# A change to a kernel

A Trainium2 kernel in raw Bass. Each change is traced through the code before it is run; then its result is given, and at the end why.

## The inputs

From the reference program:

~~~python
D_MODEL = 1024
BATCH = 1
SEQ = 512
DEPTH = 2
DEC_BATCH = 8
DEC_SEQ = 16
PAST_LEN = 256
CHUNK = 64
Q_BLOCK = 128
N_A = DEPTH // 2
N_B = DEPTH - N_A
SB_HEADS = 16
SB_HEAD_DIM = D_MODEL // SB_HEADS
SB_WIDTH = SB_HEADS * SB_HEAD_DIM
DA_HEADS = 8
DA_HEAD_DIM = D_MODEL // (2 * DA_HEADS)
DA_V_DIM = 2 * DA_HEAD_DIM
DA_WIDTH = DA_HEADS * DA_V_DIM
DA_QK_WIDTH = DA_HEADS * 2 * DA_HEAD_DIM
ROT_DIM = DA_HEAD_DIM // 4
ROPE_THETA = 500000.0
NORM_EPS = 1e-6
MASK_VALUE = -1e30
kernel_name = "yoco_stickbreak_diffattn_stream_step"
_drawn_inputs = setup_inputs
def setup_inputs(seed: int = 0) -> dict:
    key = jax.random.key(seed)
    ks = jax.random.split(key, 32)
    f32 = jnp.float32
    D = D_MODEL
    sd = D ** -0.5
    def nrm(k, shape, s=1.0):
        return jax.random.normal(k, shape, f32) * s
    def gain(k, shape):
        return 1.0 + 0.05 * jax.random.normal(k, shape, f32)
    return {
        "x_prompt": nrm(ks[0], (BATCH, SEQ, D)),
        "x_sample": nrm(ks[1], (DEC_BATCH, DEC_SEQ, D)),
        "c_prompt": nrm(ks[2], (BATCH, D)),
        "c_sample": nrm(ks[3], (DEC_BATCH, D)),
        "cache_a_k": nrm(ks[4], (N_A, DEC_BATCH, PAST_LEN, SB_HEADS, SB_HEAD_DIM)),
        "cache_a_v": nrm(ks[5], (N_A, DEC_BATCH, PAST_LEN, SB_HEADS, SB_HEAD_DIM)),
        "cache_b_k": nrm(ks[6], (DEC_BATCH, PAST_LEN, DA_HEADS, 2, DA_HEAD_DIM)),
        "cache_b_v": nrm(ks[7], (DEC_BATCH, PAST_LEN, DA_HEADS, DA_V_DIM)),
        "ln_pre_a": gain(ks[8], (N_A, D)),
        "ln_post_a": gain(ks[9], (N_A, D)),
        "mod_w_a": nrm(ks[10], (N_A, D, 3 * D), sd),
        "mod_b_a": nrm(ks[11], (N_A, 3 * D), 0.02),
        "w_in_a": nrm(ks[12], (N_A, D, 4 * SB_WIDTH), sd),
        "w_out_a": nrm(ks[13], (N_A, SB_WIDTH, D), SB_WIDTH ** -0.5),
        "ln_kv": gain(ks[14], (D,)),
        "mod_w_kv": nrm(ks[15], (D, 2 * D), sd),
        "mod_b_kv": nrm(ks[16], (2 * D,), 0.02),
        "w_kv_b": nrm(ks[17], (D, DA_QK_WIDTH + DA_WIDTH), sd),
        "ln_pre_b": gain(ks[18], (N_B, D)),
        "ln_post_b": gain(ks[19], (N_B, D)),
        "mod_w_b": nrm(ks[20], (N_B, D, 3 * D), sd),
        "mod_b_b": nrm(ks[21], (N_B, 3 * D), 0.02),
        "w_in_b": nrm(ks[22], (N_B, D, DA_QK_WIDTH + DA_WIDTH), sd),
        "w_out_b": nrm(ks[23], (N_B, DA_WIDTH, D), DA_WIDTH ** -0.5),
        "lambda_q1": nrm(ks[24], (N_B, DA_HEAD_DIM), 0.1),
        "lambda_k1": nrm(ks[25], (N_B, DA_HEAD_DIM), 0.1),
        "lambda_q2": nrm(ks[26], (N_B, DA_HEAD_DIM), 0.1),
        "lambda_k2": nrm(ks[27], (N_B, DA_HEAD_DIM), 0.1),
        "subln_b": gain(ks[28], (N_B, DA_V_DIM)),
    }
def setup_inputs(seed=0):
    import zlib
    import numpy as np
    out = dict(_drawn_inputs(seed))
    spreads = {}
    factors = {'mod_b_kv': 2.701, 'lambda_q1': 5.746, 'lambda_k1': 8.0}
    for name, (base, spread) in spreads.items():
        noise = np.random.default_rng([zlib.crc32(name.encode()), seed]).standard_normal(out[name].shape)
        drawn = base * np.exp(spread * noise) if base else spread * noise
        out[name] = __import__('jax').numpy.asarray(drawn.astype(out[name].dtype))
    for name, factor in factors.items():
        out[name] = (out[name] * factor).astype(out[name].dtype)
    return out
~~~

## The kernel

This version passes the check below. Parts that the changes do not touch are left out, as marked.

~~~python
import math
from contextlib import ExitStack
import numpy as np
import concourse.bass as bass
from concourse import mybir
from concourse.alu_op_type import AluOpType as ALU
F32 = mybir.dt.float32
BF16 = mybir.dt.bfloat16
F32R = mybir.dt.float32r
ACT = mybir.ActivationFunctionType
AX = mybir.AxisListType
P = 128
D = 1024
KT = D // P
SEQ = 512
NT = SEQ // P
NSEQ = 8
NEW = 16
TT = NT + 1
TOK = TT * P
PAST = 256
PK = PAST // P
KEYS = PAST + NEW
PAIRS = 8
HD = 64
CHUNK = 64
NC = 512
ROWS = 1 + NSEQ
# ... lines 29 to 31 left out
ROT = HD // 4
HALF = ROT // 2
LAMBDA_INIT = 0.8 - 0.6 * math.exp(-0.3)
HEAD = 8
UNITS = [(h, i) for i in (3, 2, 1, 0) for h in (0, 1)]
KB = 256
C_ID, C_SEL, C_EXP, C_EXS, C_COS, C_SIN, C_M0, C_M1 = 0, 128, 137, 265, 393, 433, 473, 474
# ... lines 39 to 46 stand in the diff
        t[p % 32 == r, C_SEL + r] = 1.0
        t[(p % 32 == r) & (p < HD), C_SE2 + r] = 1.0
        t[(p % 32 == r) & (p >= HD), C_SE2 + ROWS + r] = 1.0
# ... lines 50 to 52 left out
    inv = np.float32(500000.0) ** (-np.arange(0, ROT, 2, dtype=np.float32) / np.float32(ROT))
    for i in range(TT):
        pos = (P * i + p) if i < NT else PAST + p % NEW
# ... lines 56 to 61 stand in the diff
    for g in range(2):
        t[p, C_PAIR + P * g + NEW * (4 * g + p // 32) + p % NEW] = 1.0
    return t
def mask_table():
    q, k = np.arange(P)[:, None], np.arange(P)[None, :]
    return np.concatenate([
        np.where(k < q, 0.0, NEG), np.where(k // HD <= q // HD, 0.0, NEG),
        np.where(np.arange(NEW)[None, :] < q % NEW, 0.0, NEG), np.eye(P)], axis=1).astype(np.float32)
def build(nc, i, o):
    ctx = ExitStack()
    with ctx:
        def sb(name, shape, dt=F32):
            return ctx.enter_context(nc.sbuf_tensor(name, shape, dt))
        def sem(name):
            return ctx.enter_context(nc.semaphore(name))
# ... lines 77 to 84 left out
        X, RA, RB, RC, RD, KN = (region(20) for _ in range(6))
        X_r, RA_r = (rounded[:, 20 * KB * n:20 * KB * (n + 1)] for n in range(2))
        WR, RH = region(16), region(5)
# ... lines 88 to 91 left out
        def sub(r, a, n):
            return r[:, int(a * KB):int(a * KB) + n]
# ... lines 94 to 107 left out
        mask_sb, mask_da = maskb[:, 0:P], maskb[:, P:2 * P]
        mask_new, identb = maskb[:, 2 * P:2 * P + NEW], maskb[:, 2 * P + NEW:]
# ... lines 110 to 113 left out
        small = sb("small", [P, 64])
# ... lines 115 to 122 left out
        NF = len(PIECES)
        X_ORDER = [NT] + list(range(NT))
        first = [cut(r, a, k=KT, n=2 * P * (k1 - k0)) for (r, a), (k0, k1) in
# ... lines 126 to 133 left out
        kT, qT, v, knat, qnat = feat(RA), feat(RB), tok(RC), tok(RD), tok(KN)
        gT = [feat(RD), feat(RC)]
        xh2, hkv32, hb32 = tok(RC), feat(RD), feat(RB)
        kbT, qbT, vb, kbn, qbn, obuf = feat(RA), feat(RB), tok(RD), tok(KN), tok(X), tok(X)
# ... lines 138 to 141 left out
        pr, wT = cut(KN, 0, b=2, c=2, n=NC), cut(KN, 8, b=2, n=NC)
# ... lines 143 to 155 left out
        vnewb = [qbT[:, 2 * b:2 * b + 2, 0:SEQ] for b in range(2)]
        ktcb = [cut(KN, 8.5 * b, k=PAIRS, n=KEYS) for b in range(2)]
        qbb = cut(KN, 17, k=PAIRS, n=32)
        WTW = P + NEW
# ... lines 160 to 166 stand in the diff
            "av": i["cache_a_v"].rearrange("a s (k p) (c h) d -> (a s) p k c (h d)", p=P, c=2),
            "bk": i["cache_b_k"].rearrange("s (k p) (a h) c d -> s p k a (h c d)", p=P, a=2),
# ... lines 169 to 191 left out
        chunks = [("aq", wa, 0), ("aq", wa, 1), ("ak", wa, 2), ("ak", wa, 3), ("av", wa, 4), ("av", wa, 5),
                  ("ya", woa, 0), ("ya", woa, 1),
                  ("bk", wkv, 0), ("bk", wkv, 1), ("bv", wkv, 2), ("bv", wkv, 3), ("bq", wb, 0), ("bq", wb, 1),
                  ("yb", wob, 0), ("yb", wob, 1)]
        SL = 4
# ... lines 197 to 204 stand in the diff
            return [NT] + list(range(NT)) if ci in (YA, YA + 1) else list(range(TT))
        def weight_slot(n):
# ... lines 207 to 209 left out
        for ci, (kind, _, _) in enumerate(chunks):
# ... lines 211 to 237 left out
        for ci in range(YA):
# ... lines 239 to 253 left out
        s_const, s_mask, s_c, s_vec, s_lam_in = (sem(n) for n in ("const_in", "mask_in", "c_in", "vectors_in", "lambda_in"))
        s_x = [sem(f"x_in{t}") for t in range(TT)]
        s_spread = sem("spread_rounded")
        s_maskb, s_silu_c, s_cz, s_lam, s_lamx = (sem(n) for n in (
            "masks_cast", "silu_c", "c_zeroed", "lambda_dots", "lambda_exp"))
        s_gb, s_first = sem("gate_vectors_in"), [sem(f"first_in{n}") for n in range(NF)]
        s_w, s_mw = [sem(f"weights_in{b}") for b in range(2)], [sem(f"mod_weights_in{b}") for b in range(2)]
        s_whi_k, s_wlo_k = sem("w_high_one_k"), sem("w_low_one_k")
        s_whi, s_wlo, s_wu = sem("w_high"), sem("w_low"), sem("w_slot_used")
        s_mu, s_macc, s_msum, s_mout, s_mdone = (sem(n) for n in (
            "mod_slot_used", "mod_first_summed", "mod_partial_read", "mod_out", "mod_read"))
        s_dve = sem("dve_chain")
        s_ss, s_sqrt, s_rstd, s_xh0, s_xh = (sem(n) for n in (
            "squares_summed", "sqrt_done", "rstd_ready", "normed_first", "normed_dve"))
        NORM_DVE = [NT] + list(range(NT))
        s_tr, s_trA, s_trV = sem("transposed"), sem("transposed_read_act"), sem("transposed_read_dve")
        s_pj, s_pjA, s_pjV = sem("projected"), sem("projected_read_act"), sem("projected_read_dve")
# ... lines 271 to 276 stand in the diff
        s_gact, s_gate = sem("gate_silu"), sem("gated")
        s_zero = sem("zeroed")
        a_gs, a_gg, s_gs = sem("a_gate_sigmoid"), sem("a_gate_silu"), sem("samples_gated")
        s_gw = [[sem(f"g_weights_in{l}{b}") for b in range(2)] for l in "ab"]
        s_ghi, s_glo, s_g, s_gr = ([sem(f"g_{n}_{l}") for l in "ab"] for n in ("w_high", "w_low", "projected", "read"))
        a_z, a_sig, a_ex, a_mul, a_t, a_at, a_av, a_or = (sem("a_" + n) for n in (
            "z_ready", "sigmoids", "scanned", "a_ready", "t_ready", "at_ready", "o_ready", "o_read"))
        c_kt, c_krA, c_krV, c_q, c_z, c_sig, c_ex, c_mul, c_t, c_at, c_av, c_or, c_ot, c_od = (sem("c_" + n) for n in (
            "k_transposed", "k_read_act", "k_read_dve", "q_staged", "z_ready", "sigmoids", "scanned",
            "a_ready", "t_ready", "at_ready", "o_ready", "o_read", "o_transposed", "o_done"))
        c_k, c_v, c_vn = ([sem(f"c_{n}_in{b}") for b in range(2)] for n in ("k", "v", "vnew"))
        b_s, b_mx, b_nb, b_p, b_rc, b_c1, b_w, b_t, b_wt, b_o, b_or = (sem("b_" + n) for n in (
            "s_ready", "max", "neg_max", "p_ready", "reciprocal", "coefficient", "w_ready", "t_ready",
            "wt_ready", "o_ready", "o_read"))
        (d_kt, d_krA, d_krV, d_q, d_s, d_mx, d_nb, d_p, d_rc, d_rs, d_cm, d_wt, d_wtr, d_o, d_or) = (
            sem("d_" + n) for n in ("k_transposed", "k_read_act", "k_read_dve", "q_staged", "s_ready",
                                    "max", "neg_max", "p_ready", "reciprocal", "row_scale", "combiner", "wt_ready",
                                    "wt_read", "o_ready", "o_read"))
        d_k, d_v, d_vn, d_out = ([sem(f"d_{n}{b}") for b in range(2)] for n in ("k_in", "v_in", "vnew_in", "o_out"))
        s_osq, s_oss, s_ov, s_osr, s_og, s_oin, s_out = (sem(n) for n in (
# ... lines 297 to 308 left out
        def wait_read(eng, ci, t):
            for e, v_ in freed[ci, t]:
                eng.wait_ge({"act": s_pjA, "dve": s_pjV}[e], v_)
        def wait_chunk_read(eng, ci):
            for t in (TT - 2, TT - 1):
                wait_read(eng, ci, t)
        ALL = [("s", 0), ("s", 1)] + [("p", k) for k in range(KT)]
        ENTRY = [("s", 0), ("s", 1), ("h", (0, 0)), ("h", (0, 1)), ("h", (0, 2)), ("h", (1, 0)), ("h", (1, 1)), ("h", (1, 2)),
                 ("h", (0, 3)), ("h", (1, 3))]
# ... lines 318 to 324 stand in the diff
        def piece_of(k):
# ... lines 326 to 332 stand in the diff
            tr_of[st] = []
            for g, grp in enumerate(groups):
                engines = ["dve"] if st == "og" or grp[0] == "q" else ["act"] if st in ("xa", "xb") else [("act", "dve")[g % 2]]
                tr_of[st].append((len(uses), grp))
                uses.append((engines, banks[g % len(banks)]))
# ... lines 338 to 342 left out
        def wait_group_read(eng, st, grp):
            wait_tr_read(eng, next(n for n, g in tr_of[st] if g == grp))
# ... lines 345 to 349 left out
        def tr_dst(dst, grp):
            kind, k = grp
# ... lines 352 to 362 left out
        beside = {}
        start_steps = {(1, 1): [("first", 2)], (1, 3): [("second", 2)], (1, 4): [("turn", 4), ("turn", 5)],
                       (2, 1): [("turn", 6)], (2, 3): [("first", 3)], (3, 0): [("second", 3)], (3, 1): [("turn", 7)],
                       (3, 2): [("turn", 8)], (4, 0): [("turn", 9), ("first", 4)], (4, 2): [("second", 4)],
                       (4, 3): [("turn", 10)], (5, 0): [("turn", 11)], (5, 3): [("turn", 12)]}
        for k, idx in ((0, 4), (0, 5), (1, 6), (1, 7), (3, 8), (3, 9)):
            beside.setdefault((YB, k), []).append(("og", idx))
        for idx in range(len(ALL)):
            beside.setdefault((A0 + 4, idx + 1) if idx < 7 else (A0 + 5, idx - 6), []).append(("ka", idx))
# ... lines 372 to 379 stand in the diff
        def split_ready(eng, name, k):
# ... lines 381 to 383 left out
            elif name == "ya":
# ... lines 385 to 390 left out
        def h_columns(name):
            return slice(0, SEQ if name in ("ya", "yb") else TOK)
        tr_out = {"ka": kT, "qa": qT, "kb": kbT, "q1b": qbT}
        def beside_slot(n):
            return [g for k in (2 * (n % SL), 2 * (n % SL) + 1) for g in beside.get((n // SL, k), []) if g[0] in tr_out]
        turned = [("k", 0, c) for c in range(4)]
        for s in range(NSEQ):
# ... lines 398 to 403 stand in the diff
        def bank_b(use):
# ... lines 405 to 407 left out
        def _(sp):
            sp.dma_start(cin, i["cT"]).then_inc(s_c, 16)
            sp.dma_start(const[:, 0:C_EXP], i["consts"][:, 0:C_EXP]).then_inc(s_const, 16)
# ... lines 411 to 448 left out
            sp.dma_start(const[:, C_EXP:C_N], i["consts"][:, C_EXP:C_N]).then_inc(s_const, 16)
# ... lines 450 to 466 left out
            def gates(l, slots, between):
                def one(p):
                    sp.dma_start(wraw[p % 2].rearrange("p (k n) -> p k n", k=KT), gcols[l][:, :, P * p:P * (p + 1)])\
# ... lines 470 to 477 stand in the diff
                    between(p)
# ... lines 479 to 518 left out
            for pos, t in enumerate(tiles(YA + 1)):
                if pos == 3:
                    load(SL * B0 + 2)
                    load(SL * B0 + 3)
                sp.wait_ge(s_x2, pos + 1)
# ... lines 524 to 529 stand in the diff
            def load_vb(s, b):
                sp.wait_ge(d_o, s + (HEAD - 1))
                for k in range(PK):
# ... lines 533 to 539 stand in the diff
                    sp.wait_ge(b_s, HEAD + NT * 4)
                    load_vb(0, 0)
            gates(1, SL * YB, early_b)
            sp.wait_ge(s_glo[1], HEAD + PAIRS)
            sp.dma_start(kcb[0], caches["bk"][0]).then_inc(d_k[0], 16)
            sp.wait_ge(b_s, HEAD + NT * PAIRS)
# ... lines 546 to 570 left out
        def _(pool):
            for s in (c_q, d_q):
                pool.sem_inc(s, HEAD)
            zeros = [0]
# ... lines 575 to 619 left out
        def _(act):
# ... lines 621 to 730 left out
            def read_group(stage, idx, dst):
                n, grp = tr_of[stage][idx]
                if "act" in uses[n][0]:
                    act.wait_ge(s_tr, n + 1)
                    nc.scalar.activation(tr_dst(dst, grp), tr_bank(n, grp), ACT.Copy).then_inc(s_trA, 1)
# ... lines 736 to 774 left out
            def read_g(l, p, half):
                act.wait_ge(s_g[l], p * 2 + (HEAD + half + 1))
                nc.scalar.activation(gT[l][:, p, 320 * half:320 * (half + 1)], ps[7][:, 0:320], ACT.Copy).then_inc(s_gr[l], 1)
# ... lines 778 to 827 left out
            def split_samples(src, ready):
                for j in range(2):
                    ready(j)
                    part = (slice(None), slice(4 * j, 4 * j + 4), slice(SEQ, TOK))
# ... lines 832 to 865 left out
            nc.scalar.activation(small[:, 2:4], small[:, 0:2], ACT.Exp).then_inc(s_lamx, 1)
            stream(B0, YB, SL, gates=1)
# ... lines 868 to 877 stand in the diff
                w = P * (NT - u)
# ... lines 879 to 881 left out
            def read_o(p, u):
                act.wait_ge(b_o, p * NT + (HEAD + u + 1))
                nc.scalar.activation(obuf[:, NT - 1 - u, bass.ts(p, P)], ps[6][:, 0:P], ACT.Copy,
                                     scale=small[:, 34 + 4 * u:35 + 4 * u]).then_inc(b_or, 1)
            def pair_b(p, b, more):
                for u in range(NT):
                    if u < NT - 1:
                        exps(p, u + 1)
                    elif more:
                        exps(p + 1, 0)
                    read_wt(p, u)
                    if u:
                        read_o(p, u - 1)
                    if u == 1:
# ... lines 896 to 914 stand in the diff
                    act.wait_ge(d_wt, s + HEAD)
                    nc.scalar.activation(spr[:, g, :], ps[2 + g][:, 0:KEYS], ACT.Exp, bias=small[:, 18 + g:19 + g],
                                         scale=SCALE, accum_out=small[:, 20 + g:21 + g]).then_inc(d_p, 1)
# ... lines 918 to 976 left out
        def _(dve):
            chain = [0]
            def link(ins):
                chain[0] += 1
                ins.then_inc(s_dve, 1)
                dve.wait_ge(s_dve, chain[0])
# ... lines 983 to 1147 left out
            def b_mods(s):
                if s % 2 == 0:
                    samples_mod(hb32, hb32, s // 2, 4).then_inc(s_hb, 1)
                for k in (2 * s, 2 * s + 1):
                    prompt_mod(hb32, hb32, k, slice(0, SEQ), 4).then_inc(s_hb, 1)
            def read(ci):
                kind, c = chunks[ci][0], chunks[ci][2]
# ... lines 1155 to 1163 left out
                for t in range(TT):
                    for e, v_ in freed[ci, t]:
# ... lines 1166 to 1173 stand in the diff
                    dve.wait_ge(s_tr, n + 1)
                    nc.vector.tensor_copy(tr_dst(dst, grp), tr_bank(n, grp)).then_inc(s_trV, 1)
            def g_low(l, p, b):
                dve.wait_ge(s_ghi[l], p + (HEAD + 1))
                nc.vector.tensor_tensor(whl[:, b, 1, :], wraw[b], whl[:, b, 0, :].bitcast(F32), ALU.subtract)\
                    .then_inc(s_glo[l], 1)
            def stream(c0, c1, split=1, ahead=0, gates=None):
                for n in range(SL * c0, SL * c1):
                    ci, s = divmod(n, SL)
                    if SL * c0 + split <= n + 1 < SL * c1 + ahead:
# ... lines 1184 to 1190 stand in the diff
                        g_low(gates, 0, 0)
                    if (n, 0) in task_at:
# ... lines 1193 to 1199 left out
                    if ci == B0 + 1:
                        b_mods(s)
# ... lines 1202 to 1207 stand in the diff
            def x_norm(pos):
                t = X_ORDER[pos]
# ... lines 1210 to 1246 left out
            dve.wait_ge(s_const, 32)
            dve.wait_ge(s_mask, 16)
            nc.vector.tensor_copy(spread, const[:, C_EXP:C_EXP + 2 * P]).then_inc(s_spread, 1)
            nc.vector.tensor_copy(maskb[:, :], maskf).then_inc(s_maskb, 1)
            dve.wait_ge(s_lam_in, 32)
# ... lines 1252 to 1261 stand in the diff
                x1, x2 = h4[:, :, :, 0:HALF], h4[:, :, :, HALF:ROT]
                cs, sn = (const[:, c_ + HALF * t0:c_ + HALF * t1].rearrange("p (t d) -> p t d", t=tt).unsqueeze(2)
                          .to_broadcast([P, tt, c, HALF]) for c_ in (C_COS, C_SIN))
                size = tt * c * HALF
                tm = [tmp[:, size * n_:size * (n_ + 1)].rearrange("p (t k d) -> p t k d", t=tt, k=c) for n_ in range(3)]
                nc.vector.tensor_tensor(tm[0], x1, cs, ALU.mult)
                nc.vector.tensor_tensor(tm[1], x2, sn, ALU.mult)
                link(nc.vector.tensor_tensor(tm[2], x1, sn, ALU.mult))
                link(nc.vector.tensor_tensor(x1, tm[0], tm[1], ALU.subtract))
                link(nc.vector.tensor_tensor(tm[0], x2, cs, ALU.mult))
                nc.vector.tensor_tensor(x2, tm[2], tm[0], ALU.add).then_inc(s_rot, 1)
# ... lines 1273 to 1281 left out
            def mul(p, u):
# ... lines 1283 to 1285 left out
                nc.vector.tensor_tensor(b, b, ex[:, u % 2, 0:w - 1], ALU.mult).then_inc(a_mul, 1)
# ... lines 1287 to 1337 left out
            def sample_low(src, n):
                for j in range(2):
                    dve.wait_ge(s_hhs, 2 * n + j + 1)
                    part = (slice(None), slice(4 * j, 4 * j + 4), slice(SEQ, TOK))
                    nc.vector.tensor_tensor(hlo[part], src[part], hhi[part].bitcast(F32), ALU.subtract).then_inc(s_hls, 1)
            def take_o(s):
                dve.wait_ge(c_ot, s + (HEAD + 1))
                for h in range(2):
                    rows = slice(HD * h, HD * (h + 1))
                    own = bank_a(("o", s, 0))[rows, 0:2 * P].rearrange("p (a n) -> p a n", a=PAIRS)[:, :, NEW * h:NEW * (h + 1)]
                    ins = nc.vector.tensor_copy(qT[rows, :, bass.ds(s * NEW + SEQ, NEW)], own)
# ... lines 1349 to 1369 left out
            dve.wait_ge(a_gg, HEAD + KT)
            for j in range(2):
                part = (slice(None), slice(4 * j, 4 * j + 4), slice(SEQ, TOK))
                nc.vector.tensor_tensor(qT[part], qT[part], gT[0][part], ALU.mult).then_inc(s_gs, 1)
# ... lines 1374 to 1379 left out
            link(nc.vector.tensor_scalar(neglam[:, :], small[:, 10:11], -LAMBDA_INIT, None, ALU.add))
            link(nc.vector.scalar_tensor_tensor(sgn[:, :], const[:, C_M1:C_M1 + 1], neglam[:, 0:1],
                                                const[:, C_M0:C_M0 + 1], ALU.mult, ALU.add))
            stream(B0, YB, SL, gates=1)
            dve.wait_ge(s_stored["bk"], 32)
# ... lines 1385 to 1396 stand in the diff
                l, r, c1 = 32 + 4 * u, 34 + 4 * u, 48 + u
                dve.wait_ge(b_p, p * (2 * NT) + (HEAD + 2 * u + 2))
                dve.wait_ge(b_or, p * NT + (HEAD + u + 1 - NT))
                nc.vector.reciprocal(small[:, r:r + 2], small[:, l:l + 2]).then_inc(b_rc, 1)
                dve.wait_ge(b_rc, p * NT + (HEAD + u + 1))
                nc.vector.scalar_tensor_tensor(small[:, c1:c1 + 1], small[:, l:l + 1], small[:, r + 1:r + 2], neglam[:, :],
                                               ALU.mult, ALU.mult).then_inc(b_c1, 1)
# ... lines 1404 to 1429 stand in the diff
                for g in range(2):
                    dve.wait_ge(d_s, s * 2 + (HEAD + g + 1))
                    nc.vector.tensor_reduce(small[:, 16 + g:17 + g], ps[2 + g][:, 0:KEYS], AX.X, ALU.max).then_inc(d_mx, 1)
                    dve.wait_ge(d_mx, s * 2 + (HEAD + g + 1))
                    nc.vector.tensor_scalar(small[:, 18 + g:19 + g], small[:, 16 + g:17 + g], -SCALE, None, ALU.mult)\
# ... lines 1435 to 1437 left out
                for g in range(2):
                    dve.wait_ge(d_p, s * 2 + (HEAD + g + 1))
                    nc.vector.reciprocal(small[:, 22 + g:23 + g], small[:, 20 + g:21 + g]).then_inc(d_rc, 1)
# ... lines 1441 to 1444 left out
                    nc.vector.tensor_scalar(cmat[:, g, :], const[:, C_PAIR + P * g:C_PAIR + P * (g + 1)],
                                            small[:, 24 + g:25 + g], None, ALU.mult).then_inc(d_cm, 1)
            def head_sums(t):
                dve.wait_ge(s_osq, t + (HEAD + 1))
                out = osum[:, bass.ts(t, PAIRS)]
                nc.vector.tensor_reduce(out, osq.rearrange("p c (h e) -> p c h e", e=P), AX.X, ALU.add).then_inc(s_oss, 1)
            def head_variance(c0, c1):
                dve.wait_ge(s_oss, HEAD + c1)
                c = slice(PAIRS * c0, PAIRS * c1)
                nc.vector.tensor_scalar(osum[:, c], osum[:, c], 1.0 / P, EPS, ALU.mult, ALU.add).then_inc(s_ov, 1)
# ... lines 1455 to 1458 left out
            def head_norm(t, a=0, b=2):
                half = PAIRS // 2
# ... lines 1461 to 1509 left out
        def _(pe):
# ... lines 1511 to 1565 left out
            def turn(stage, idx):
                src = tr_src[stage]
                n, (kind, k) = tr_of[stage][idx]
                same = [m for m in range(n) if uses[m][1] == uses[n][1]]
                if same:
                    wait_tr_read(pe, same[-1])
                if stage == "og":
                    pe.wait_ge(s_og, 2 * (NT if kind == "p" else TT))
                for b in range(PIECES[k][1] - PIECES[k][0] if kind == "q" else 4):
                    if kind == "h":
                        t, f = 2 * k[0] + b % 2, 2 * k[1] + b // 2
                    else:
                        t, f = (b, k) if kind == "p" else (NT, PIECES[k][0] + b if kind == "q" else 4 * k + b)
                    if stage == "xa":
                        if idx == 1 and t == X_ORDER[-1]:
                            keep_warm(ps[0], 7)
                        pe.wait_ge(s_xh0, X_ORDER.index(t) + 1)
                    if stage == "og" and t == NT:
                        f = 2 * (f % 4) + f // 4
                    if stage == "xb":
                        pe.wait_ge(s_xh, NORM_DVE.index(t) + 1)
                    last = tp(ps[uses[n][1]][:, P * b:P * (b + 1)], src[:, t, P * f:P * (f + 1)], ident)
                last.then_inc(s_tr, 1)
# ... lines 1589 to 1591 left out
            def project(ci, name):
# ... lines 1593 to 1614 left out
                for step, (k, t) in enumerate(steps):
# ... lines 1616 to 1643 left out
                        pe.wait_ge(s_hls, (2 if name == "yb" else 0) + k // 4 + 1)
                    if k == 0 and ci:
# ... lines 1646 to 1652 stand in the diff
                        last = parts(ps[t][:, :], (hhi[:, k, tt], hlo[:, k, tt]), w, k == 0, k == KT - 1)
                    if k == KT - 1:
                        last.then_inc(s_pj, 1)
                    if step < ends[k]:
                        continue
                    if kk and s < SL - 1:
                        last.then_inc(s_wu, 1)
                    for m in batches_at.get((n, kk), ()):
                        side_mods(m)
                    if (n, kk) in task_at:
                        if task_at[n, kk] == NF:
                            wait_stage_read(pe, "xa")
                            pe.wait_ge(s_const, 32)
                        second(task_at[n, kk])
            pe.wait_ge(s_silu_c, 1)
            pe.wait_ge(s_const, 16)
# ... lines 1669 to 1679 left out
            def gate(l, p, b, n):
                half, kq = divmod(n, 4)
# ... lines 1682 to 1686 left out
                for k in (2 * kq, 2 * kq + 1):
                    tt = slice(320 * half, 320 * (half + 1))
                    last = parts(ps[7][:, 0:320], (w[0][:, k, :], w[1][:, k, :]), (hhi[:, k, tt], hlo[:, k, tt]),
# ... lines 1690 to 1702 left out
            def turn_a(p, u):
# ... lines 1704 to 1706 left out
                for j in range(q + 1):
                    last = tp(ps[4 + u % 2][:, P * j:P * (j + 1)], beta[:, u % 4, P * j:P * (j + 1)], ident)
# ... lines 1709 to 1759 left out
            def scores_s(s, ktcs, b, q, k_read, staged, ready, free, add_mask):
# ... lines 1761 to 1763 left out
                for g in range(2):
                    pe.wait_ge(free, s * 2 + (HEAD + g - 1))
                    for j in range(4):
                        last = mm(ps[2 + g][32 * j:32 * j + 32, 0:KEYS], q[:, 4 * g + j, :], ktcs[b][:, 4 * g + j, :],
# ... lines 1768 to 1774 left out
            def turn_o(s, b):
                pe.wait_ge(c_or, s + (HEAD + 1))
                read_a(*(turned[-2] if s == NSEQ - 1 else turned[turned.index(("o", s, 0)) - 3]))
                for g in range(2):
                    last = tp(bank_a(("o", s, 0))[:, P * g:P * (g + 1)], so[:, b, P * g:P * (g + 1)], ident)
                last.then_inc(c_ot, 1)
            def sample_a(s, b, more, first=False):
# ... lines 1782 to 1785 left out
                for g in range(2):
                    pe.wait_ge(c_mul, s * 2 + (HEAD + g + 1))
                    pe.wait_ge(c_at, s * 2 + (HEAD + g - 1))
                    for k in range(3):
                        w = P if k < 2 else NEW
                        last = tp(ps[4 + g][0:w, P * k:P * (k + 1)], sbeta[:, g, P * k:P * k + w], ident)
# ... lines 1792 to 1797 left out
                for k in range(3):
                    w = P if k < 2 else NEW
                    for g in range(2):
                        if k == 0:
                            pe.wait_ge(c_at, s * 2 + (HEAD + g + 1))
                        for j in range(4):
                            pair = slice(P * (4 * g + j), P * (4 * g + j + 1))
                            v_ = vc[b][:, k, g, P * j:P * (j + 1)] if k < 2 else vnew[b][0:NEW, pair]
                            last = mm(ps[6][32 * j:32 * j + 32, P * g:P * (g + 1)], sAT[0:w, g, k, 32 * j:32 * j + 32], v_,
                                      start=k == 0 and g == 0, stop=k == 2, skip_group_check=True)
                last.then_inc(c_av, 1)
# ... lines 1809 to 1818 left out
                project(ci, "ya")
# ... lines 1820 to 1833 stand in the diff
            def turn_b(p, u):
                pe.wait_ge(b_w, p * NT + (HEAD + u + 1))
                pe.wait_ge(b_wt, p * NT + (HEAD + u - 1))
                for j in range(NT - u):
                    last = tp(ps[4 + u % 2][:, P * j:P * (j + 1)], pr[:, u % 2, 0, P * j:P * (j + 1)], ident)
                last.then_inc(b_t, 1)
            def values_b(p, u):
                pe.wait_ge(b_wt, p * NT + (HEAD + u + 1))
                pe.wait_ge(b_or, p * NT + (HEAD + u))
                for j in range(NT - u):
                    last = mm(ps[6][:, 0:P], wT[:, u % 2, P * j:P * (j + 1)], vb[:, j, P * p:P * (p + 1)],
                              start=j == 0, stop=j == NT - 1 - u)
                last.then_inc(b_o, 1)
# ... lines 1847 to 1873 stand in the diff
            wait_stage_read(pe, "q1b")
            for u in range(2):
                wait_read(pe, YB - 1, 2 * u)
# ... lines 1877 to 1887 stand in the diff
                if more:
                    turn_k(kcb, turned_b, bank_b, read_b, d_k, 1, d_kt, s + 1)
                pe.wait_ge(d_cm, s * 2 + (HEAD + 2))
                pe.wait_ge(d_wtr, s + HEAD)
                for k in range(3):
                    w = P if k < 2 else NEW
                    for g in range(2):
                        last = mm(ps[4][0:w, P * k:P * (k + 1)], spr[:, g, P * k:P * k + w], cmat[:, g, :],
                                  start=g == 0, stop=g == 1)
                last.then_inc(d_wt, 1)
# ... lines 1898 to 1906 left out
                for k in range(3):
                    w = P if k < 2 else NEW
                    for g in range(2):
                        for j in range(4):
                            hh = 4 * g + j
                            v_ = vcb[b][:, k, g, P * j:P * (j + 1)] if k < 2 else vnewb[b][0:NEW, g, P * j:P * (j + 1)]
                            last = mm(ps[5][32 * j:32 * j + 32, P * g:P * (g + 1)], swT[0:w, k, NEW * hh:NEW * hh + 32], v_,
# ... lines 1914 to 1927 left out
def kernel(**inputs):
# ... lines 1929 to 1944 left out
    ins = {n: nc.dram_tensor(f"in_{n}", x.shape, F32, kind="ExternalInput").ap() for n, x in arrays.items()}
    outs = {n: nc.dram_tensor(f"out_{n}", shape, F32, kind="ExternalOutput").ap() for n, shape in _OUTS}
    ins["x_scratch"] = nc.dram_tensor("x_scratch", (P, TT, D), F32, kind="Internal").ap()
    ins["o_scratch"] = nc.dram_tensor("o_scratch", (NSEQ, NEW, 2, 4, P), F32, kind="Internal").ap()
# ... lines 1949 to 1951 left out
~~~

## The check

Each version is built for the chip and then run in the instruction-level simulator with its race detector on. The run must end, and the outputs must be finite and agree with the reference within bounds. A version can fail by a data race, a semaphore race, a deadlock, NaN or inf, wrong values, a read of memory that it has not written, or a refusal by the build. The simulator fills memory that was never written with NaN and refuses most reads of bytes that still belong to an earlier tile.

## Change 1, to the kernel above

~~~diff
--- before.py
+++ after.py
@@ -39,8 +39,10 @@
 C_PAIR = 475
 C_SE2 = C_PAIR + 2 * P
 C_N = C_SE2 + 2 * ROWS
+C_TURN = C_N
+C_ALL = C_TURN + 2 * SEQ
 def constant_table():
-    t = np.zeros((P, C_N), np.float32)
+    t = np.zeros((P, C_ALL), np.float32)
     p = np.arange(P)
     t[p, C_ID + p] = 1.0
     for r in range(ROWS):
@@ -56,6 +58,9 @@
         ang = pos.astype(np.float32)[:, None] * inv[None, :].astype(np.float32)
         t[:, C_COS + HALF * i:C_COS + HALF * (i + 1)] = np.cos(ang)
         t[:, C_SIN + HALF * i:C_SIN + HALF * (i + 1)] = np.sin(ang)
+    ang = np.arange(SEQ, dtype=np.float32)[None, :] * inv[p // 4 % HALF, None].astype(np.float32)
+    t[:, C_TURN:C_TURN + SEQ] = np.cos(ang)
+    t[:, C_TURN + SEQ:C_ALL] = np.sin(ang)
     comp = (p // NEW) % 2
     t[:, C_M0] = comp == 0
     t[:, C_M1] = comp == 1
@@ -160,7 +165,10 @@
         swT = cut(KN, 18, k=3, n=WTW)
         gate0 = G[0][:, :, :].rearrange("p a n -> p (a n)")
         spr, cmat, osb = cut(gate0, 0, g=2, n=KEYS), cut(gate0, 3, g=2, n=P), cut(gate0, 4, b=4, n=2 * P)
+        MOVES = 16 * 12
         osq = qbT[:, 4:6, 0:SEQ]
+        rot1, rot2, rsin1, rsin2 = (gate0[:, SEQ * n:SEQ * (n + 1)] for n in range(4))
+        tcos, tsin = (sub(RH, 2 * n, SEQ) for n in range(2))
         ps = [ctx.enter_context(nc.psum_tensor(f"bank{b}", [P, NC], F32)) for b in range(8)]
         caches = {
             "ak": i["cache_a_k"].rearrange("a s (k p) (c h) d -> (a s) p k c (h d)", p=P, c=2),
@@ -197,8 +205,8 @@
         A0, YA, B0, YB = 0, 6, 8, 14
         dst_of = {"ak": knat, "av": v, "aq": qnat, "bk": kbn, "bv": vb, "bq": qbn}
         def chunk_dst(kind, c, t):
-            if kind == "aq" and t < NT:
-                return qT[:, NT * c + t, 0:SEQ]
+            if kind in ("aq", "bq") and t < NT:
+                return (qT if kind == "aq" else qbT)[:, NT * c + t, 0:SEQ]
             return dst_of[kind][:, t, NC * (c % 2):NC * (c % 2 + 1)]
         freed, count = {}, {"act": 0, "dve": 0}
         def tiles(ci):
@@ -271,6 +279,8 @@
         s_hhi, s_hlo, s_hhs, s_hls = sem("h_high"), sem("h_low"), sem("h_high_samples"), sem("h_low_samples")
         s_stored = {n: sem("stored_" + n) for n in ("ak", "av", "bk", "bv")}
         s_rot = sem("rotated")
+        s_qmove, s_qr = sem("q_pairs_moved"), sem("q_pairs_rotated")
+        q_out = nc.dram_tensor("q_scratch", (2, 2, 2, HALF, NT, SEQ), F32, kind="Internal").ap()
         s_yv, s_ysr, s_yr, s_x2, s_xr, s_xs = (sem(n) for n in (
             "y_variance", "y_sqrt", "y_rstd", "x_updated", "x_back", "x_spilled"))
         s_ekv, s_ehi, s_elo, s_hb = (sem(n) for n in ("entry_modulated", "entry_high", "entry_low", "h_b_modulated"))
@@ -318,7 +328,6 @@
         ENTRY_TURNS = {(YA + 1, 20): (0, 1), (YA + 1, 35): (2, 3), (B0, 2): (4,), (B0, 9): (5, 6), (B0, 13): (7,), (B0, 15): (8,),
                        (B0, 17): (9,)}
         ENTRY_LOW = [0, 2, 3, 1] + list(range(4, len(ENTRY)))
-        HALVES = [[("s", 0)] + [("p", k) for k in range(4)], [("p", k) for k in range(4, KT)] + [("s", 1)]]
         OPENING = [("q", 0), ("p", 0), ("q", 1), ("p", 1)]
         for q in (2, 3, 4):
             OPENING += [("p", PIECES[q][0]), ("q", q), ("p", PIECES[q][0] + 1)]
@@ -326,7 +335,7 @@
             return next(q for q, (k0, k1) in enumerate(PIECES) if k0 <= k < k1)
         STAGES = [("xa", OPENING, (6, 7)), ("qa", ALL[:2], (6,)), ("ka", ALL, (6,)),
                   ("xb", ENTRY, (5, 6, 7)), ("kb", ALL, (5, 6, 7)),
-                  ("q1b", HALVES[0], (5, 6, 7)), ("q2b", HALVES[1], (7, 4, 6, 5, 4)),
+                  ("q1b", ALL[0:1], (5,)), ("q2b", ALL[1:2], (4,)),
                   ("og", ALL[2:] + ALL[:2], (7, 6, 5))]
         tr_of, uses = {}, []
         for st, groups, banks in STAGES:
@@ -372,8 +381,7 @@
             if idx < 2:
                 beside.setdefault((A0 + 2, idx + 1), []).append(("qa", idx))
             beside.setdefault((YB - 2, idx // 2), []).append(("kb", idx))
-        for idx in range(len(HALVES[0])):
-            beside.setdefault((YB - 1, idx + 3), []).append(("q1b", idx))
+        beside[YB - 1, 3] = [("q1b", 0)]
         LATE_SLOT = SL * YB + 2
         H_BASE = {"xa": 0, "ya": KT, "b": 2 * KT, "yb": 3 * KT}
         h_src = {"xa": h32a, "ya": feat(RB), "b": hb32, "yb": gT[1]}
@@ -398,6 +406,9 @@
             turned += [("k", s + 1, c) for c in range(4)] if s + 1 < NSEQ else []
             turned += [("o", s - 1, 0)] if s else []
         turned.append(("o", NSEQ - 1, 0))
+        PLACE = (0, 1, 3, 2)
+        def score_cols(u):
+            return slice(0, P) if u == 3 else slice(P * u, SEQ)
         turned_b = [("k", s, c) for s in range(NSEQ) for c in range(4)]
         def bank_a(use):
             return ps[7] if use == turned[-1] else ps[(0, 1, 7)[turned.index(use) % 3]]
@@ -470,8 +481,10 @@
                         .then_inc(s_gw[l][p % 2], 16)
                 sp.wait_ge(s_wlo, slots - 1)
                 one(0)
+                between(0)
                 sp.wait_ge(s_wlo, slots)
                 one(1)
+                between(1)
                 for p in range(2, PAIRS):
                     sp.wait_ge(s_glo[l], HEAD + p - 1)
                     one(p)
@@ -524,6 +537,26 @@
                 sp.dma_start(x_scratch[:, t, :], x[:, t, :]).then_inc(s_xs, 16)
             for n in range(SL * B0 + 4, SL * YB):
                 load(n)
+            sp.dma_start(RH[:, 0:2 * SEQ], i["consts"][:, C_TURN:C_ALL]).then_inc(s_const, 16)
+            def qb_rows(h, n, c):
+                return qbT[HD * c + HALF * n:HD * c + HALF * (n + 1), 4 * h:4 * (h + 1), 0:SEQ]
+            def gather(h):
+                wait_chunk_read(sp, YB - 2 + h)
+                for n in range(2):
+                    for c in range(2):
+                        sp.dma_start(q_out[h, n, c], qb_rows(h, n, c)).then_inc(s_qmove, 16)
+                sp.wait_ge(s_qmove, MOVES * h + 64)
+                for n, part in enumerate((rot1, rot2)):
+                    sp.dma_start(part[HD * h:HD * (h + 1), :], q_out[h, n].rearrange("c r p n -> (c r p) n")).then_inc(s_qmove, 16)
+            def put_back(h):
+                sp.wait_ge(s_qr, 2 * (h + 1))
+                for n, part in enumerate((rot1, rot2)):
+                    sp.dma_start(q_out[h, n].rearrange("c r p n -> (c r p) n"), part[HD * h:HD * (h + 1), :]).then_inc(s_qmove, 16)
+                sp.wait_ge(s_qmove, MOVES * h + 128)
+                for n in range(2):
+                    for c in range(2):
+                        sp.dma_start(qb_rows(h, n, c), q_out[h, n, c]).then_inc(s_qmove, 16)
+            gather(0)
             def load_kb(s, b):
                 sp.wait_ge(d_kt, s * 4 + (HEAD - 4))
                 sp.dma_start(kcb[b], caches["bk"][s]).then_inc(d_k[b], 16)
@@ -533,7 +566,13 @@
                     sp.dma_start(vcb[b][:, k], caches["bv"][s, :, k]).then_inc(d_v[b], 16)
                 sp.dma_start(vnewb[b][0:NEW], bv_rows[s].rearrange("q (c n) -> q c n", c=2)).then_inc(d_vn[b], 16)
             def early_b(p):
-                if p == 2:
+                if p == 0:
+                    put_back(0)
+                elif p == 1:
+                    gather(1)
+                elif p == 3:
+                    put_back(1)
+                elif p == 2:
                     sp.dma_start(kcb[1], caches["bk"][1]).then_inc(d_k[1], 16)
                 elif p == 6:
                     sp.wait_ge(s_stored["bv"], 32)
@@ -868,10 +907,10 @@
             act.wait_ge(s_stored["bk"], 32)
             def exps(p, u):
                 w = P * (NT - u)
-                act.wait_ge(b_nb, p * NT + (HEAD + u + 1))
+                act.wait_ge(b_nb, p * NT + (HEAD + (1, 3, 4, 4)[u]))
                 act.wait_ge(b_t, p * NT + (HEAD + u - 1))
                 for c in range(2):
-                    nc.scalar.activation(pr[:, u % 2, c, 0:w], ps[2 * (u % 2) + c][:, SEQ - w:SEQ], ACT.Exp,
+                    nc.scalar.activation(pr[:, u % 2, c, 0:w], ps[2 * (u % 2) + c][:, score_cols(u)], ACT.Exp,
                                          bias=small[:, 16 + 4 * u + c:17 + 4 * u + c], scale=SCALE,
                                          accum_out=small[:, 32 + 4 * u + c:33 + 4 * u + c]).then_inc(b_p, 1)
             def read_wt(p, u):
@@ -896,19 +935,16 @@
                         read_g(1, p, 0)
                         if more:
                             g_high(1, p + 1, 1 - b)
+                read_g(1, p, 1)
                 if more:
                     read_o(p, NT - 1)
-                read_g(1, p, 1)
-            read_group("q2b", 0, qbT)
             exps(0, 0)
-            for idx in range(1, NT):
-                read_group("q2b", idx, qbT)
             with act.Fori(0, PAIRS // 2 - 1) as it:
                 for b in range(2):
                     pair_b(it * 2 + b, b, True)
             pair_b(PAIRS - 2, 0, True)
             pair_b(PAIRS - 1, 1, False)
-            read_group("q2b", NT, qbT)
+            read_group("q2b", 0, qbT)
             def exps_s(s):
                 for g in range(2):
                     act.wait_ge(d_nb, s * 2 + (HEAD + g + 1))
@@ -1166,8 +1202,6 @@
                         if e == "dve":
                             dve.wait_ge(s_pj, TT * ci + t + 1)
                             nc.vector.tensor_copy(chunk_dst(kind, c, t), ps[t][:, :]).then_inc(s_pjV, 1)
-                    if ci == YB - 1 and t < NT:
-                        rotate_tile(t)
             def read_group(stage, idx, dst):
                 n, grp = tr_of[stage][idx]
                 if "dve" in uses[n][0]:
@@ -1184,7 +1218,7 @@
                         w_low(n + 1)
                     if n == SL * (YB - 1):
                         wait_chunk_read(dve, YB - 2)
-                        rotate(qbn, gate0, 0, PAIRS)
+                        rotate(qbn, X, 0, PAIRS, NT, TT)
                     for stage, idx in beside_slot(n):
                         read_group(stage, idx, tr_out[stage])
                     if gates is not None and n == SL * c1 - 1:
@@ -1202,6 +1236,9 @@
                     if ci == 11:
                         h_low("b", 2 * s)
                         h_low("b", 2 * s + 1)
+                    if n == SL * (YB - 1) + 1:
+                        for step in range(6):
+                            turn_pairs(0, step)
                     if n == SL * 10 - 1:
                         wait_chunk_read(dve, 9)
                         rotate(kbn, gate0, 0, 2 * PAIRS)
@@ -1252,10 +1289,22 @@
             link(nc.vector.tensor_tensor(lamv[:, 0:3:2, :], lamv[:, 0:3:2, :], lamv[:, 1:4:2, :], ALU.mult))
             nc.vector.tensor_reduce(small[:, 0:2], lamv[:, 0:3:2, :], AX.X, ALU.add).then_inc(s_lam, 1)
             link(nc.vector.tensor_scalar(subs[:, :], subs[:, :], 1.0 - LAMBDA_INIT, None, ALU.mult))
-            def rotate_tile(t):
-                wait_read(dve, YB - 1, t)
-                dve.wait_ge(s_rot, 2 + t)
-                rotate(qbn, gate0[:, 3 * PAIRS * HALF * t:], PAIRS, 2 * PAIRS, t, t + 1)
+            def turn_pairs(h, step):
+                a = slice(HD * h, HD * (h + 1))
+                if step == 0:
+                    dve.wait_ge(s_const, 48)
+                    dve.wait_ge(s_qmove, MOVES * h + 96)
+                    nc.vector.tensor_tensor(rsin1[a], rot1[a], tsin[a], ALU.mult)
+                elif step == 1:
+                    link(nc.vector.tensor_tensor(rsin2[a], rot2[a], tsin[a], ALU.mult))
+                elif step == 2:
+                    nc.vector.tensor_tensor(rot1[a], rot1[a], tcos[a], ALU.mult)
+                elif step == 3:
+                    link(nc.vector.tensor_tensor(rot2[a], rot2[a], tcos[a], ALU.mult))
+                elif step == 4:
+                    nc.vector.tensor_tensor(rot1[a], rot1[a], rsin2[a], ALU.subtract).then_inc(s_qr, 1)
+                else:
+                    nc.vector.tensor_tensor(rot2[a], rot2[a], rsin1[a], ALU.add).then_inc(s_qr, 1)
             def rotate(a, tmp, c0, c1, t0=0, t1=TT):
                 c, tt = c1 - c0, t1 - t0
                 h4 = a[:, t0:t1, HD * c0:HD * c1].rearrange("p t (k d) -> p t k d", d=HD)
@@ -1385,12 +1434,12 @@
             def maxes(p, u):
                 w = P * (NT - u)
                 mx, nb = small[:, 12:14], small[:, 16 + 4 * u:18 + 4 * u]
-                dve.wait_ge(b_s, p * NT + (HEAD + u + 1))
-                dve.wait_ge(b_nb, p * NT + (HEAD + u))
+                dve.wait_ge(b_s, p * NT + (HEAD + (1, 3, 4, 3)[u]))
+                dve.wait_ge(b_nb, p * NT + (HEAD + PLACE[u]))
                 for c in range(2):
-                    ins = nc.vector.tensor_reduce(small[:, 12 + c:13 + c], ps[2 * (u % 2) + c][:, SEQ - w:SEQ], AX.X, ALU.max)
+                    ins = nc.vector.tensor_reduce(small[:, 12 + c:13 + c], ps[2 * (u % 2) + c][:, score_cols(u)], AX.X, ALU.max)
                 ins.then_inc(b_mx, 1)
-                dve.wait_ge(b_mx, p * NT + (HEAD + u + 1))
+                dve.wait_ge(b_mx, p * NT + (HEAD + PLACE[u] + 1))
                 nc.vector.tensor_scalar(nb, mx, -SCALE, None, ALU.mult).then_inc(b_nb, 1)
             def combine(p, u):
                 w = P * (NT - u)
@@ -1404,26 +1453,31 @@
                 dve.wait_ge(b_c1, p * NT + (HEAD + u + 1))
                 nc.vector.scalar_tensor_tensor(pr[:, u % 2, 0, 0:w], pr[:, u % 2, 1, 0:w], small[:, c1:c1 + 1],
                                                pr[:, u % 2, 0, 0:w], ALU.mult, ALU.add).then_inc(b_w, 1)
-            def pair_b(p, b, more, first=False):
+            def pair_b(p, b, more, p_turn=None):
                 for u in range(NT):
                     combine(p, u)
-                    if first and u == 0:
-                        maxes(0, 1)
-                        read_group("q2b", 3, qbT)
+                    if p_turn is not None and u + 4 * p_turn >= 2:
+                        turn_pairs(1, u + 4 * p_turn - 2)
                     if u == 2 and more:
                         g_low(1, p + 1, 1 - b)
-                    if u < 2:
-                        maxes(p, u + 2)
-                    elif more:
-                        maxes(p + 1, u - 2)
-            maxes(0, 0)
-            read_group("q2b", 1, qbT)
+                    if u == 0:
+                        maxes(p, 2)
+                    if u == 2 and more:
+                        maxes(p + 1, 0)
+                    if u == 3 and more:
+                        maxes(p + 1, 1)
+                        maxes(p + 1, 3)
+            for u in (0, 1, 3):
+                maxes(0, u)
             for b in range(2):
-                pair_b(b, b, True, first=b == 0)
+                pair_b(b, b, True, p_turn=b)
             with dve.Fori(1, PAIRS // 2 - 1) as it:
                 for b in range(2):
                     pair_b(it * 2 + b, b, True)
-            rotate_tile(NT)
+            wait_read(dve, YB - 1, NT)
+            dve.wait_ge(s_rot, 2)
+            dve.wait_ge(s_qmove, 2 * MOVES)
+            rotate(qbn, gate0, PAIRS, 2 * PAIRS, NT, TT)
             pair_b(PAIRS - 2, 0, True)
             pair_b(PAIRS - 1, 1, False)
             def soft_s(s, tile=None):
@@ -1646,7 +1700,7 @@
                         wait_read(pe, ci - 1, t)
                     w = [weight_slot(n)[:, a, :].rearrange("p (k n) -> p k n", k=2)[:, kk, :] for a in range(2)]
                     tt = slice(P * t, P * (t + 1))
-                    if chunks[ci][0] == "aq" and t < NT:
+                    if chunks[ci][0] in ("aq", "bq") and t < NT:
                         wf = [part[:, P * t:P * (t + 1)] for part in w]
                         last = parts(ps[t][:, :], wf, (hhi[:, k, 0:SEQ], hlo[:, k, 0:SEQ]), k == 0, k == KT - 1)
                     else:
@@ -1820,14 +1874,20 @@
             for ci in range(B0, YB):
                 project(ci, "kv" if ci < B0 + 4 else "b")
             def scores_b(p, u):
+                pe.wait_ge(b_p, p * (2 * NT) + (HEAD + 2 * u - 2))
+                if p % 4 == 0 and u == 0:
+                    pe.wait_ge(s_qmove, MOVES * (p // 4 + 1))
+                score_tiles(p, u)
+                if u == 1:
+                    score_tiles(p, 3)
+            def score_tiles(p, u):
                 q = NT - 1 - u
-                w = P * (q + 1)
-                pe.wait_ge(b_p, p * (2 * NT) + (HEAD + 2 * u - 2))
+                w, a = P * (q + 1), score_cols(u).start
                 for half in range(2):
                     n = w - CHUNK * (1 - half)
                     for c in range(2):
                         rows = slice(HD * c, HD * (c + 1))
-                        last = mm(ps[2 * (u % 2) + c][CHUNK * half:CHUNK * (half + 1), SEQ - w:SEQ - w + n],
+                        last = mm(ps[2 * (u % 2) + c][CHUNK * half:CHUNK * (half + 1), a:a + n],
                                   qbT[rows, p, P * q + CHUNK * half:P * q + CHUNK * (half + 1)], kbT[rows, p, 0:n],
                                   start=True, stop=True, skip_group_check=True)
                 last.then_inc(b_s, 1)
@@ -1847,27 +1907,21 @@
             def pair_b(p, b, more):
                 for u in range(NT):
                     if (p, u) == (0, 0):
-                        wait_group_read(pe, "q2b", HALVES[1][0])
                         gate(1, p, b, 2 * u)
-                    if u < 2:
-                        scores_b(p, u + 2)
-                    elif more:
+                    if u == 0:
+                        scores_b(p, 2)
+                    elif u > 1 and more:
                         scores_b(p + 1, u - 2)
-                    if (p, u) == (0, 0):
-                        wait_group_read(pe, "q2b", HALVES[1][1])
-                    else:
+                    if (p, u) != (0, 0):
                         gate(1, p, b, 2 * u)
-                    if (p, u) == (0, 1):
-                        wait_group_read(pe, "q2b", HALVES[1][2])
-                        wait_group_read(pe, "q2b", HALVES[1][3])
                     turn_b(p, u)
                     if u:
                         values_b(p, u - 1)
                     gate(1, p, b, 2 * u + 1)
                 if not more:
                     pe.wait_ge(b_wt, p * NT + (HEAD + NT - 1))
-                    pe.wait_ge(s_rot, 7)
-                    turn("q2b", NT)
+                    pe.wait_ge(s_rot, 3)
+                    turn("q2b", 0)
                     turn_k(kcb, turned_b, bank_b, read_b, d_k, 1, d_kt, 0, gates_read=s_gr[1])
                 values_b(p, NT - 1)
             wait_stage_read(pe, "kb")
@@ -1877,11 +1931,10 @@
                 wait_read(pe, YB - 1, 2 * u + 1)
                 for c in range(2):
                     mm(ps[2 * u + c][:, SEQ - P:SEQ], identb, mask_da, start=True, stop=True)
+                    if u == 1:
+                        mm(ps[2 * u + c][:, score_cols(3)], identb, mask_da, start=True, stop=True)
                 scores_b(0, u)
             wait_chunk_read(pe, YB - 1)
-            for idx in range(NT):
-                pe.wait_ge(s_rot, 6)
-                turn("q2b", idx)
             for p in range(PAIRS):
                 pair_b(p, p % 2, p + 1 < PAIRS)
             def sample_b(s, b, more):
~~~

### Trace

1. Hunks in order.
- The table gains 1024 columns (C_TURN..C_ALL): cos/sin of positions 0..511, row frequency `inv[p // 4 % HALF]`.
- New views: rot1, rot2, rsin1, rsin2 on gate0 columns 0..2047; tcos, tsin on RH columns 0..1023; MOVES = 192.
- `chunk_dst` sends bq tiles t<4 to qbT; PE uses the aq operand form for bq.
- New semaphores s_qmove and s_qr, and DRAM q_out.
- Stages q1b and q2b shrink to one group each, on banks 5 and 4.
- PLACE and score_cols: tile u=3 moves to columns 0:128 of banks 2 and 3.
- SP gains a table load, gather(0/1), put_back(0/1), and between(0), between(1).
- ACT: new b_nb waits, score columns, and read_g moved before read_o. DVE: rotate on X scratch, turn_pairs, reordered maxes, final rotate.
- PE: score_tiles, a s_qmove wait, a second mask matmul, s_rot 3.

2. Is the transposed projection right? Weight columns 128t are stationary and `hhi[:, k, 0:SEQ]` is moving, so the output is [128 features, 512 tokens] for pair 4c+t. That matches `qbT[:, NT * c + t, 0:SEQ]`. qbT shares RB with hb32. hb32's last printed prompt reads are `h_low("b", ...)` at ci 11, and chunk 12 consumes hlo before its s_pj, so the overwrite follows.

3. Do the angle rows match? q_out[h, n] is flattened as (c r p), so row = 32c + 4r + p. Then row//4 % 8 = r, and adding 64h leaves r unchanged. The rows are HD*c + HALF*n + r with n = 0, 1, the two rotary halves. Steps 0 to 5 form x1·cos − x2·sin and x2·cos + x1·sin. The link after step 1 covers rsin1 and rsin2, and the link after step 3 covers rot1 and rot2. All operands share partitions 64h..64h+63, which is legal on VectorE.

4. Space: rsin2 ends at column 2048, the same end as osb (1024 + 4·256). The RH load is 1024 columns of 1280. Earlier users of RH are in lines left out. `turn_pairs` waits `s_const, 48`, the sum of all three loads, so the table is written before it is read.

5. Can gather(0) hang? It follows load(55), and DVE runs w_low(54) at n=53 before turn_pairs(0). The DMAs wait on chunk 12 reads, finished before chunk 13. DVE needs s_qmove 96, which is 64 + 32. put_back(0) comes after `s_wlo, 55`; DVE reaches w_low for that before n=53 or at n=53, ahead of turn_pairs. No cycle appears.

6. Score ordering. PE order per pair is u = 0, 1, 3, 2, so b_s counts 1, 2, 3, 4, and maxes waits (1,3,4,3). Negative maxima finish in places 1, 2, 4, 3 for u = 0..3, and exps waits (1,3,4,4), so exps(1) starts after u=3's maximum has read banks 2 and 3. Writing banks 2 and 3 for p+1 waits b_p 8(p+1)+HEAD, all of pair p's exponentials. Writing u=2 waits 8p+2, and p+1, u=0 waits 8p+6, which covers u=2. Middle trip p=3: scores_b(4,0) waits HEAD+30, met after exps(3,2), which ACT issues in its u=1 trip.

7. Mask: half 0 leaves the last 64 columns of each window unwritten. For u=3 these are 64..127, filled by the new mask matmul, and u=1 begins at 128. The second start clears bits, not data, and these score matmuls do not accumulate.

8. ACT reorder: read_g(1,p,1) needs PE's u=3 gate, which follows values_b(p,2). That waits b_or HEAD+4p+2, given by read_o(p,1) earlier in ACT's order. It closes.

9. turn_pairs(1): p_turn 0 gives steps 0, 1 at u=2, 3, and p_turn 1 gives steps 2..5. put_back(1) comes at between(3), after one(3); pairs 2 and 3 have their weights, and p=4 waits s_qmove 384. The last wait counts every transfer.

10. Sample path: s_rot is 1 for kbn, 2 and 3 for qbn. PE waits 3 before `turn("q2b", 0)`. The scratch X columns 0..191 lie in qbn tile 0, no longer written by bq; the spill wait for X is not printed. The final rotate reuses gate0 after `s_qmove, 2 * MOVES`, so put_back(1) has read rot1.

11. Now the partial waits on s_qmove. Issue totals: gather(0) reaches 64 then 96; put_back(0) 128 then 192; gather(1) 256 then 288; put_back(1) 320 then 384. SP's waits at 64, 128, 256 and 320 (192+128) each equal all increments issued so far. DVE's 96 and 288 do too, since put_back waits for s_qr from DVE.

12. PE's wait differs: `if p % 4 == 0 and u == 0: pe.wait_ge(s_qmove, MOVES * (p // 4 + 1))` needs 192 at p=0. SP issues the last four put_back(0) writes, `sp.dma_start(qb_rows(h, n, c), q_out[h, n, c])`, and put_back returns without a wait for 192. Next come `sp.wait_ge(s_wlo, slots)`, one(1), then gather(1): `wait_chunk_read(sp, YB - 2 + h)`, and four more DMAs on the same s_qmove.

13. Does anything order those four behind the landing of put_back(0), or behind PE's wait? s_wlo comes from DVE's weight split. wait_chunk_read for chunk 13 asks s_pjA and s_pjV, raised by readers of the projection. Neither requires s_qmove ≥ 192, and PE reaches its wait only after projecting chunk 13. So eight DMAs may be in flight: at 128, three writes of put_back(0) (48) plus one read of gather(1) (16) give 192 with one row group of qbT still unrotated.

14. Does the shared SP queue order them? The Trainium skill's DMA page, "DMA: Bandwidth & Descriptors", says completion is not FIFO per issuing engine, and that two DMAs in flight sharing one semaphore can pass a wait before the earlier has landed. Queue order does not close it. DRAM slices differ by h, so no data dependency holds gather(1) back either. The other printed streams use a semaphore per buffer (d_k, d_v, s_gw, s_x).

15. Weighing: values, masks, counts and slot order close; RH's earlier use and X's spill stay unseen. The one open fault is PE's wait for 192, which increments from gather(1) can meet in place of put_back(0)'s. In ordinary timing chunk 13's readers probably delay gather(1) past the landing, so numbers would likely be right, and the detector's check of the wait is what would refuse the run. The forecast is a semaphore race, with a pass as the alternative if one queue's DMAs are taken as ordered.

Verdict before the run: it fails with a semaphore race (chance of passing: 33 in 100).

### Result

The version failed with a semaphore race.

~~~text
SemaphoreRace: SP (I-393) increments semaphore 157:q_pairs_moved from 192 to 208 and is not ordered after PE (I-8522)'s wait for it >= 192, which can be met by SP (I-385) (incremented it to 144), SP (I-386) (incremented it to 160), SP (I-387) (incremented it to 176), SP (I-388) (incremented it to 192) and also by SP (I-386) (incremented it to 160), SP (I-387) (incremented it to 176), SP (I-388) (incremented it to 192) and this update: on hardware the wait may pass after either.
~~~

## Trying a fix

Steps 12 and 13 found it: SP I-393, the first increment of `gather(1)` (192 to 208), can replace one of I-386 to I-388 in PE I-8522's wait for 192. It must follow `put_back(0)`'s landing; an SP wait supplies that without another semaphore.

~~~diff
--- before.py
+++ after.py
@@ -570,4 +570,5 @@
                     put_back(0)
                 elif p == 1:
+                    sp.wait_ge(s_qmove, MOVES)
                     gather(1)
                 elif p == 3:
~~~

With SP holding `gather(1)` until 192, its increments come after all those that PE's wait counts, which makes that wait safe. The waits for 64, 96, 128, 256, 288, 320 and 384 already have this order. No cycle arises: `put_back(0)` needs nothing issued later by SP. A hidden second fault in the reordered maxima, the final rotation or the reuse of `gate0` is the remaining risk, so a pass is the likelier outcome. Chance of passing: 77 in 100.

The patched version passed the check.

The try named the wrong increments: the message's second set keeps I-386 to I-388 and leaves out I-385, so I-393 stands in for I-385, the first of `put_back(0)`'s last four writes. The run confirms that SP's added wait closes the reported race; the patched version was not run on a chip. It cures the fault and keeps the whole change, giving up only the overlap of `gather(1)` with the end of `put_back(0)`. The cause's "must follow" is too strong: increments ordered after PE's wait would be safe too. The other printed waits on `s_qmove` need no mending.

## Why change 1 failed

An increment that a wait did not count is safe when ordered after that wait or after the increments it counted. The Trainium skill's page "DMA: Bandwidth & Descriptors" gives the reason: completion is not FIFO per issuing engine. Before the change DVE rotated the queries in `qbn` without these transfers, and in the printed lines PE's "q2b" turns waited for `s_rot`, with no DMA count; the waits of the "q1b" turns are in lines left out. A chip may be harmed: PE could read rows of `qbT` before their rotated values land.

The trace in hindsight. The trace's forecast was right, and steps 12 to 14 decided it. One aside is too broad: step 14 says that the other printed streams use a semaphore per buffer, but `s_const` counts three loads and `s_xs` one spill per tile. The argument does not rest on it. Step 11's totals 64, 96, 128, 192, 256, 288, 320 and 384 recount correctly. Step 15's guess that chunk 13's readers probably delay `gather(1)` past the landing is shown by no run. Steps 4 and 10 left RH's earlier use and X's spill to unprinted lines; the patched version keeps both accesses and passed, so the simulator raised no objection there, which settles nothing about the chip. Step 9's wait for 384 has no later increments and is unaffected.

To carry over. When one DMA semaphore counts several batches, for every wait on a partial total check that each increment it does not count is ordered after that wait or after the increments it counts, not merely issued later on the same queue.
